# A change to a kernel

A Trainium2 kernel in Tile for eight cores. Each change is traced through the code before it is run; then its result is given, and at the end why.

## The inputs

From the reference program:

~~~python
D_MODEL = 2048
BATCH = 1
SEQ = 512
DEPTH = 1
CHUNK = 64
MIX_WIDTH = D_MODEL
SSM_WIDTH = MIX_WIDTH // 2
POOL_WIDTH = MIX_WIDTH - SSM_WIDTH
SSM_GROUP = 16
SSM_GROUPS = SSM_WIDTH // SSM_GROUP
SSM_STATE = 64
POOL_WINDOWS = (2, 4, 8, 16)
POOL_GROUPS = len(POOL_WINDOWS)
POOL_GROUP = POOL_WIDTH // POOL_GROUPS
D_FF = ((8 * D_MODEL // 3 + 255) // 256) * 256
EPS = 1e-6
DT_MIN = 1e-3
DT_MAX = 1e-1
kernel_name = "hybrid_s5_multiscale_pool_block"
_drawn_inputs = setup_float32
def setup_float32(seed: int = 0) -> dict:
    key = jax.random.key(0)
    ks = jax.random.split(key, 24)
    f32 = jnp.float32
    nrm = lambda k, shape, s: jax.random.normal(k, shape, f32) * s
    gain = lambda k, shape: 1.0 + 0.02 * jax.random.normal(k, shape, f32)
    G, P, H = SSM_GROUPS, SSM_STATE, SSM_GROUP
    lam_im0 = jnp.pi * jnp.arange(P, dtype=f32)
    return {
        "x": jax.random.normal(ks[0], (BATCH, SEQ, D_MODEL), f32),
        "norm_mix": gain(ks[1], (DEPTH, D_MODEL)),
        "w_in": nrm(ks[2], (DEPTH, D_MODEL, MIX_WIDTH), D_MODEL ** -0.5),
        "lambda_re": -0.5 + 0.01 * jax.random.normal(ks[3], (DEPTH, G, P), f32),
        "lambda_im": lam_im0 + 0.01 * jax.random.normal(ks[4], (DEPTH, G, P), f32),
        "log_step": jax.random.uniform(ks[5], (DEPTH, G), f32, math.log(DT_MIN), math.log(DT_MAX)),
        "b_re": nrm(ks[6], (DEPTH, G, P, H), (2.0 * H) ** -0.5),
        "b_im": nrm(ks[7], (DEPTH, G, P, H), (2.0 * H) ** -0.5),
        "c_re": nrm(ks[8], (DEPTH, G, H, P), (2.0 * P) ** -0.5),
        "c_im": nrm(ks[9], (DEPTH, G, H, P), (2.0 * P) ** -0.5),
        "d_skip": nrm(ks[10], (DEPTH, G, H), 1.0),
        "w_glu": nrm(ks[11], (DEPTH, SSM_WIDTH, SSM_WIDTH), SSM_WIDTH ** -0.5),
        "b_glu": nrm(ks[12], (DEPTH, SSM_WIDTH), 0.01),
        "w_pool": nrm(ks[13], (DEPTH, POOL_GROUPS, POOL_GROUP, POOL_GROUP), POOL_GROUP ** -0.5),
        "b_pool": nrm(ks[14], (DEPTH, POOL_GROUPS, POOL_GROUP), 0.01),
        "pool_scale": gain(ks[15], (DEPTH, POOL_WIDTH)),
        "w_out": nrm(ks[16], (DEPTH, MIX_WIDTH, D_MODEL), MIX_WIDTH ** -0.5),
        "norm_ffn": gain(ks[17], (DEPTH, D_MODEL)),
        "w_gate": nrm(ks[18], (DEPTH, D_MODEL, D_FF), D_MODEL ** -0.5),
        "w_up": nrm(ks[19], (DEPTH, D_MODEL, D_FF), D_MODEL ** -0.5),
        "w_down": nrm(ks[20], (DEPTH, D_FF, D_MODEL), D_FF ** -0.5),
        "norm_final": gain(ks[21], (D_MODEL,)),
    }
def setup_float32(seed=0):
    import zlib
    import numpy as np
    out = dict(_drawn_inputs(seed))
    spreads = {}
    factors = {'norm_mix': 4.434,
     'lambda_re': 64.0,
     'lambda_im': 31.0,
     'log_step': 31.904,
     'b_re': 43.608,
     'b_im': 44.04,
     'c_re': 43.84,
     'c_im': 43.552,
     'b_glu': 186.409,
     'b_pool': 8.0,
     'pool_scale': 5.025,
     'norm_ffn': 12.511,
     'norm_final': 21.157}
    for name, (base, spread) in spreads.items():
        noise = np.random.default_rng([zlib.crc32(name.encode()), seed]).standard_normal(out[name].shape)
        drawn = base * np.exp(spread * noise) if base else spread * noise
        out[name] = __import__('jax').numpy.asarray(drawn.astype(out[name].dtype))
    for name, factor in factors.items():
        out[name] = (out[name] * factor).astype(out[name].dtype)
    return out
def setup_inputs():
    return {k: jnp.asarray(v).astype(jnp.bfloat16) for k, v in setup_float32(0).items()}
~~~

## The kernel

This version passes the check below.

~~~python
from contextlib import ExitStack
import ml_dtypes
import numpy as np
import concourse.bass as bass
from concourse import mybir
F32 = mybir.dt.float32
BF = mybir.dt.bfloat16
ALU = mybir.AluOpType
ACT = mybir.ActivationFunctionType
AX = ("core_a", "core_b", "hbm")
NCH = 64
T = 8
L = 512
D = 2048
DFF = 704
EPS = 1e-6
TWO_PI = 6.283185307179586
C1 = 6.28125
C2 = float(np.float32(0.0019350051879882812))
C3 = TWO_PI - C1 - C2
MAGIC = 12582912.0
def input_shard_spec():
    g = (None, AX)
    return {
        "x": (None, AX, None),
        "w_out": (None, None, AX),
        "w_glu": (None, None, AX),
        "b_glu": g,
        "lambda_re": g + (None,),
        "lambda_im": g + (None,),
        "log_step": g,
        "b_re": g + (None, None),
        "b_im": g + (None, None),
        "c_re": g + (None, None),
        "c_im": g + (None, None),
        "d_skip": g + (None,),
        "norm_ffn": g,
        "w_gate": (None, None, AX),
        "w_up": (None, None, AX),
        "w_down": (None, AX, None),
    }
def _consts():
    p = np.arange(128)
    f = {}
    f["ident"] = np.eye(128)
    f["halves"] = p[:, None] % 64 == p[None, :] % 64
    f["tok"] = p[:, None] % 64 == np.arange(64)[None, :]
    gp = p // 64
    f["gp"] = np.stack([gp == 0, gp == 1, -1.0 * (gp == 0), -1.0 * (gp == 1)], 1)
    cg = (p // 16) % 2
    f["cg"] = np.stack([cg == 0, cg == 1], 1)
    f["mult"] = np.tile(np.concatenate([np.arange(8), 8.0 * np.arange(NCH), np.arange(9)]), (128, 1))
    f["sel"] = np.concatenate([(p[:, None] % 16 + 16 * h) == np.arange(32)[None, :] for h in range(2)], 1)
    f["bd"] = p[:, None] // 16 == p[None, :] // 16
    f["jsum"] = p[:, None] % 16 == p[None, :] % 16
    off, cols, n = {}, [], 0
    for k, v in f.items():
        off[k] = (n, n + v.shape[1])
        n += v.shape[1]
        cols.append(v.astype(np.float32))
    fc = np.concatenate(cols, 1).astype(ml_dtypes.bfloat16)
    band = np.zeros((8, 128, 176), ml_dtypes.bfloat16)
    for r in range(8):
        w = (2, 4, 8, 16)[r // 2]
        d = np.arange(144)[None, :] - p[:, None]
        full = np.where((d >= 0) & (d < w), 1.0 / w, 0.0) - (d == 0)
        band[r, :, 0:144] = full
        cnt = np.minimum(np.arange(1, 17), w)[None, :]
        first = np.where((d[:, :16] >= 0) & (d[:, :16] < w), 1.0 / cnt, 0.0) - (d[:, :16] == 0)
        hi = first.astype(ml_dtypes.bfloat16)
        band[r, :, 144:160] = hi
        band[r, :, 160:176] = first - hi.astype(np.float64)
    return fc, off, band.reshape(1024, 176)
def kernel(tc, ins, outs):
    nc = tc.nc
    mul, add, sub = ALU.mult, ALU.add, ALU.subtract
    fc_np, off, band_np = _consts()
    fc_d = nc.inline_tensor(fc_np, name="c_bf")
    band_d = nc.inline_tensor(band_np, name="c_band")
    V, G, S, P, TE = nc.vector, nc.gpsimd, nc.sync, nc.scalar, nc.tensor
    pools = {}
    def open_pool(name, kind="sbuf", **kw):
        es = ExitStack()
        p = es.enter_context((tc.sbuf_pool if kind == "sbuf" else tc.psum_pool)(name=name, bufs=1, **kw))
        pools[name] = p
        return p, es
    KEEP = set("sq wg wu w5 hT00 hT01 hT10 hT11 ho st_own st ff rff xr gfin fc vA vB ones mhalf ones_bf sts rt drt jsf".split())
    PA = set("xo xT_own0 xT_own1 xT0 xT1 xg0 xg1 w_in Zr0 Zi0 Zr1 Zi1 junk zm01 zm02 zm03 zm04 zm11 zm12 zm13 zm14 cnr cni bnr bni c20 c21 em chp chr chw smp smr smw vec vecb nmx".split())
    PB = set("wd part0 part1 part2 part3 recv0 recv1 recv2 recv3 yo0 yo1 yo2 yo3 fin0 fin1 fin2 fin3".split())
    PC = set("pl_own pl0 pl1 g_own gT0 gT1 y_own0 y_own1 yT0 yT1 t1 t2 zin z t3 t4 h320 h321 hg0 hg1 hb sg0 sg1".split())
    def t(name, shape, dt=F32, **kw):
        pool = "sb" if name in KEEP else "pa" if name in PA else "pb" if name in PB else "pc" if name in PC else "mid" if "ps2" not in pools else "pb"
        return pools[pool].tile(shape, dt, name=name, **kw)
    sb, es_sb = open_pool("sb")
    mid, es_mid = open_pool("mid")
    pa, es_pa = open_pool("pa")
    manual = ExitStack()
    manual.enter_context(tc.manual_schedule(engines={mybir.EngineType.SP, mybir.EngineType.PE, mybir.EngineType.DVE, mybir.EngineType.Activation, mybir.EngineType.Pool}))
    ones = t("ones", [128, 128])
    V.memset(ones[:], 1.0)
    mhalf = t("mhalf", [128, 4])
    V.memset(mhalf[:], -0.5)
    ones_bf = t("ones_bf", [128, 1], BF)
    V.memset(ones_bf[:], 1.0)
    xo = t("xo", [128, 1024], BF)
    for h, q in ((0, S), (1, P)):
        q.dma_start(out=xo[64 * h:64 * h + 64, :], in_=ins["x"][0, :, 1024 * h:1024 * h + 1024])
    fc = t("fc", [128, fc_np.shape[1]], BF)
    G.dma_start(out=fc[:, 0:407], in_=fc_d[:, 0:407])
    nmx = t("nmx", [16, 128], BF)
    P.dma_start(out=nmx[:], in_=ins["norm_mix"][0].rearrange("(k p) -> k p", p=128))
    vec = t("vec", [12, 128], BF)
    ls = t("ls", [4, 2], BF)
    P.dma_start(out=ls[:], in_=ins["log_step"][0].rearrange("(q g) -> q g", g=2))
    G.dma_start(out=vec[4:8, :], in_=ins["lambda_re"][0].rearrange("(q g) p -> q (g p)", g=2))
    G.dma_start(out=vec[8:12, :], in_=ins["lambda_im"][0].rearrange("(q g) p -> q (g p)", g=2))
    warm = t("warm", [128, 1])
    P.activation(warm[:], ones[:, 0:1], ACT.Exp)
    vecb = t("vecb", [20, 128], BF)
    G.dma_start(out=vecb[0:8, :], in_=ins["b_pool"][0].rearrange("k (e p) -> (k e) p", p=128))
    G.dma_start(out=vecb[8:16, :], in_=ins["pool_scale"][0].rearrange("(k p) -> k p", p=128))
    G.dma_start(out=vecb[16:18, :], in_=ins["norm_ffn"][0].rearrange("(k p) -> k p", p=128))
    G.dma_start(out=vecb[18:19, :], in_=ins["b_glu"][:, :])
    G.dma_start(out=vecb[19:20, :], in_=ins["d_skip"][0].rearrange("g h -> (g h)").unsqueeze(0))
    pid = S.partition_id()
    w_in = t("w_in", [128, 16, 2, 128], BF)
    wsrc = ins["w_in"][0].rearrange("(k p) n -> p k n", p=128)
    S.dma_start(out=w_in[:, :, 0, :], in_=wsrc[:, :, bass.ds(pid * 128, 128)])
    cf = {k: fc[:, a:b] for k, (a, b) in off.items()}
    ident, sel = cf["ident"], cf["sel"]
    cn = [t("cnr", [128, 64], BF), t("cni", [128, 64], BF)]
    bn = [t("bnr", [128, 4, 16], BF), t("bni", [128, 4, 16], BF)]
    for i, nm in enumerate(("re", "im")):
        S.dma_start(out=bn[i][:], in_=ins["b_" + nm][0].rearrange("(q g) p h -> (g p) q h", g=2))
    for i, nm in enumerate(("re", "im")):
        S.dma_start(out=cn[i][:], in_=ins["c_" + nm][0].rearrange("g h p -> (g h) p"))
    S.dma_start(out=fc[:, 407:], in_=fc_d[:, 407:])
    wv_load = S.dma_start(out=w_in[:, :, 1, :], in_=wsrc[:, :, bass.ds(pid * 128 + 1024, 128)])
    band = t("band", [128, 176], BF)
    S.dma_start(out=band[:], in_=band_d[bass.ds(pid * 128, 128), :])
    wp = t("wp", [128, 8, 256], BF)
    S.dma_start(out=wp[:], in_=ins["w_pool"][0].rearrange("k (e p) d -> p (k e) d", p=128))
    w_out = t("w_out", [128, 16, 256], BF)
    S.dma_start(out=w_out[:, 8:16], in_=ins["w_out"][0, 1024:2048].rearrange("(k p) n -> p k n", p=128))
    w_glu = t("w_glu", [128, 8, 128], BF)
    S.dma_start(out=w_glu[:], in_=ins["w_glu"][0].rearrange("(k p) n -> p k n", p=128))
    S.dma_start(out=w_out[:, 0:8], in_=ins["w_out"][0, 0:1024].rearrange("(k p) n -> p k n", p=128))
    wg = t("wg", [128, 16, DFF], BF)
    wu = t("wu", [128, 16, DFF], BF)
    w5 = t("w5", [128, 16, 128], BF)
    chain, depth = [], [4]
    def wload(out, in_):
        d = S.dma_start(out=out, in_=in_)
        if len(chain) >= depth[0]:
            tc.add_manual_dep(d.ins, chain[-depth[0]].ins.name, mybir.DependencyInfo(mybir.DependencyClass.Sync, mybir.DependencyReason.DATA), reason="pace")
        chain.append(d)
        return d
    def wsub(nm):
        return ins[nm][0].rearrange("(R e p) n -> p R e n", p=128, e=2)
    def pieces(c0, c1):
        return [(w[:].rearrange("p (R e) n -> p R e n", e=2)[:, R:R + 2, e, c0:c1], wsub(nm)[:, R:R + 2, e, c0:c1]) for e in range(2) for R in range(0, 8, 2) for w, nm in ((wg, "w_gate"), (wu, "w_up"))]
    block = pieces(0, 384)
    for p_ in block[:7]:
        wload(*p_)
    xT_own = [t(f"xT_own{i}", [128, 512], BF) for i in range(2)]
    xT = [t(f"xT{i}", [128, 8, 512], BF) for i in range(2)]
    xr = t("xr", [128, 8, 2, 64], BF)
    hT = [[t(f"hT{i}{k}", [128, 8, 256], BF) for k in range(2)] for i in range(2)]
    ho = t("ho", [128, 8, 8, 16], BF)
    st_own, st = t("st_own", [128, 4]), t("st", [128, 8, 4])
    state = {}
    def collective(shared, n):
        es = ExitStack()
        state["cc"] = es.enter_context(tc.collective(replica_groups=[list(range(8))], shared_outs=[x[:] for x in shared], sems=n))
        state["sems"] = list(state["cc"].sems)
        return es
    def send(dst, src, **kw):
        cc, sem = state["cc"], state["sems"].pop(0)
        inc = cc.remote_dma_broadcast_einops(dst, src, remote_sem=sem, **kw)
        cc.wait_inc(sem, inc, acquire=[dst])
    AGP = "R p f -> S p R f"
    ps, es_ps = open_pool("ps1", "psum")
    cc1 = collective([xT[0], xT[1], xr], 3)
    def r(shape, dt=F32, name="r"):
        return ps.tile(shape, dt, name=name, tag="r", bufs=2)
    def h2(shape, dt=F32, name="h2"):
        return ps.tile(shape, dt, name=name, tag="h2", bufs=2)
    gpf = t("gpf", [128, 6])
    V.tensor_copy(gpf[:, 0:4], cf["gp"])
    V.tensor_copy(gpf[:, 4:6], cf["cg"])
    rho = t("rho", [128, 2, 4, NCH])
    G.memset(rho[:, :, :, 0:1], 0.0)
    junk = t("junk", [128, 1024], BF)
    ssx = t("ssx", [128, 2])
    P.activation(junk[:, 0:512], xo[:, 0:512], ACT.Square, scale=float(D) ** -0.5, accum_out=ssx[:, 0:1])
    halves = t("halves", [128, 128])
    V.tensor_copy(halves[:], cf["halves"])
    V.scalar_tensor_tensor(junk[:, 512:1024], xo[:, 512:1024], 1.0 / D, xo[:, 512:1024], mul, mul, accum_out=ssx[:, 1:2])
    gps = h2([128, 16], BF)
    TE.transpose(gps[:], nmx[:], ident[0:16, 0:16])
    tps = []
    def flip(i):
        tp = r([128, 4, 128], BF)
        for kk in range(4):
            TE.transpose(tp[:, kk, :], xo[:, 512 * i + 128 * kk:512 * i + 128 * kk + 128], ident)
        tps.append(tp[:].rearrange("p k (h t) -> p k h t", h=2))
    flip(0)
    pss = h2([128, 512])
    TE.matmul(pss[:, 0:2], halves[:], ssx[:], start=True, stop=True)
    flip(1)
    gm = t("gm", [128, 16])
    V.tensor_copy(gm[:], gps[:])
    V.tensor_copy(vec[0:4, :].rearrange("q (g p) -> q g p", g=2), ls[:].unsqueeze(2).to_broadcast([4, 2, 64]))
    ms = t("ms", [128, 1])
    pss1 = t("pss1", [128, 1])
    V.tensor_copy(pss1[:], pss[:, 1:2])
    V.scalar_tensor_tensor(ms[:], pss[:, 0:1], EPS, pss1[:], add, add)
    r64 = t("r64", [128, 1])
    G.tensor_tensor(r64[:], ms[:], mhalf[:, 0:1], ALU.pow)
    xraw = t("xraw", [128, 16, 64], BF)
    xg = [t(f"xg{i}", [128, 4, 2, 64]) for i in range(2)]
    gmv = gm[:].rearrange("p (h i k) -> p i k h", h=2, i=2)
    def gained(i):
        V.tensor_tensor(xg[i][:], tps[i], gmv[:, i].unsqueeze(3).to_broadcast([128, 4, 2, 64]), mul)
        P.copy(xraw[:].rearrange("p (h i k) t -> p i k h t", h=2, i=2)[:, i], tps[i])
    gained(0)
    vps = h2([128, 12], BF)
    TE.transpose(vps[:], vec[:], ident[0:12, 0:12])
    dr = t("dr", [128, 64])
    V.tensor_scalar(dr[:], cf["tok"], r64[:], 0.5, mul, mul)
    vA = t("vA", [128, 12])
    V.tensor_copy(vA[:], vps[:])
    lam_r, lam_i = vA[:, 4:8], vA[:, 8:12]
    step = t("step", [128, 4])
    P.activation(step[:], vA[:, 0:4], ACT.Exp)
    lq, l2, inv = t("lq", [128, 4]), t("l2", [128, 4]), t("inv", [128, 4])
    are, th = t("are", [128, 4]), t("th", [128, 4])
    a0, _ = off["mult"]
    em = t("em", [128, 4, 9])
    n0, fr = t("n0", [128, 4]), t("fr", [128, 4])
    def chain1():
        V.tensor_tensor(lq[:], lam_r, lam_r, mul)
        V.tensor_tensor(l2[:], lam_i, lam_i, mul)
        V.tensor_tensor(th[:], lam_i, step[:], mul)
        V.tensor_tensor(are[:], lam_r, step[:], mul)
        V.tensor_scalar(n0[:], th[:], 1.0 / TWO_PI, MAGIC, mul, add)
        V.tensor_tensor(em[:], are[:].unsqueeze(2).to_broadcast([128, 4, 9]), fc[:, a0 + 72:a0 + 81].unsqueeze(1).to_broadcast([128, 4, 9]), mul)
        P.activation(em[:], em[:], ACT.Exp)
    def chain2():
        V.tensor_scalar(n0[:], n0[:], -MAGIC, None, add)
        V.tensor_tensor(lq[:], lq[:], l2[:], add)
        V.scalar_tensor_tensor(fr[:], n0[:], -C1, th[:], mul, add)
        V.reciprocal(inv[:], lq[:])
        V.scalar_tensor_tensor(fr[:], n0[:], -C2, fr[:], mul, add)
    def trig_args(nm, n, mcol, meanwhile=None):
        fl, rn, w = (t(nm + x, [128, 2, 4, n]) for x in "prw")
        V.scalar_tensor_tensor(fl[:, 0], fr[:].unsqueeze(2).to_broadcast([128, 4, n]), 1.0 / TWO_PI, fc[:, mcol:mcol + n].unsqueeze(1).to_broadcast([128, 4, n]), mul, mul)
        if meanwhile:
            meanwhile()
        V.tensor_scalar(fl[:, 1], fl[:, 0], 0.25, None, add)
        V.tensor_scalar(rn[:], fl[:], MAGIC, -MAGIC, add, add)
        V.tensor_tensor(w[:], fl[:], rn[:], sub)
        return w
    def trig_vals(nm, n, w):
        o = t(nm + "o", [128, 2, 4, n])
        P.activation(o[:], w[:], ACT.Sin, scale=6.283185)
        return o
    chain1()
    prx = h2([128, 512])
    TE.matmul(prx[:, 0:64], ones[:], dr[:], start=True, stop=True)
    wsc = ps.tile([128, 4, 512], F32, name="wsc", tag="psB")
    for _ in range(11):
        TE.matmul(wsc[:, 0], ident, xo[:, 0:512], start=True, stop=True)
    rbc = prx[:, 0:64].unsqueeze(1).to_broadcast([128, 8, 64])
    def scaled(i):
        xs = V.tensor_tensor(xT_own[i][:].rearrange("p (k t) -> p k t", t=64), xg[i][:].rearrange("p k h t -> p (k h) t"), rbc, mul)
        send(xT[i][:], xT_own[i][:], repeat=AGP)
        return xs
    scaled(0)
    chain2()
    sm = trig_args("sm", 8, a0, lambda: V.tensor_tensor(xg[1][:], tps[1], gmv[:, 1].unsqueeze(3).to_broadcast([128, 4, 2, 64]), mul))
    scs = trig_vals("sm", 8, sm)
    P.copy(xraw[:].rearrange("p (h i k) t -> p i k h t", h=2, i=2)[:, 1], tps[1])
    xs = scaled(1)
    send(xr[:], xraw[:].rearrange("d (S m) t -> d S m t", m=2), rearrange="R d S m t -> S d R m t")
    tc.add_manual_dep(wv_load.ins, xs.ins.name, mybir.DependencyInfo(mybir.DependencyClass.Sync, mybir.DependencyReason.DATA), reason="pace")
    pr, pi = t("pr", [128, 4, 8]), t("pi", [128, 4, 8])
    V.tensor_tensor(pr[:], em[:, :, 0:8], scs[:, 1], mul)
    V.tensor_tensor(pi[:], em[:, :, 0:8], scs[:, 0], mul)
    M = [t("Mr", [128, 4, 2]), t("Mi", [128, 4, 2])]
    nr = t("nr", [128, 4])
    qa = [t(f"qa{i}", [128, 4]) for i in range(4)]
    V.tensor_scalar(nr[:], pr[:, :, 1], -1.0, None, add)
    V.tensor_tensor(qa[1][:], pi[:, :, 1], lam_i, mul)
    V.tensor_tensor(qa[2][:], pi[:, :, 1], lam_r, mul)
    V.tensor_tensor(qa[0][:], nr[:], lam_r, mul)
    V.tensor_tensor(qa[3][:], nr[:], lam_i, mul)
    V.tensor_tensor(qa[0][:], qa[0][:], qa[1][:], add)
    V.tensor_tensor(qa[2][:], qa[2][:], qa[3][:], sub)
    V.tensor_tensor(M[0][:, :, 0], qa[0][:], inv[:], mul)
    V.tensor_tensor(M[1][:, :, 0], qa[2][:], inv[:], mul)
    Yc, CT = [t("Yr", [128, 4, 16]), t("Yi", [128, 4, 16])], []
    G.tensor_copy(M[0][:, :, 1], pr[:, :, 1])
    G.tensor_copy(M[1][:, :, 1], pi[:, :, 1])
    ZM = [[t(f"ZM{i}{k}", [128, 8, 4, 2, 16], BF) for k in range(2)] for i in range(2)]
    def cmul(E1, E2, out_r, out_i, ar, ai, br, bi, shape, nm):
        p1, p2, p3, p4 = (t(nm + x, shape) for x in "1234")
        if E1 is E2:
            E1.tensor_tensor(p1[:], ar, br, mul)
            E1.tensor_tensor(p2[:], ai, bi, mul)
            E1.tensor_tensor(out_r, p1[:], p2[:], sub)
            E1.tensor_tensor(p3[:], ar, bi, mul)
            E1.tensor_tensor(p4[:], ai, br, mul)
            E1.tensor_tensor(out_i, p3[:], p4[:], add)
            return
        E2.tensor_tensor(p3[:], ar, bi, mul)
        E1.tensor_tensor(p1[:], ar, br, mul)
        E1.tensor_tensor(p2[:], ai, bi, mul)
        E2.tensor_tensor(p4[:], ai, br, mul)
        E1.tensor_tensor(out_r, p1[:], p2[:], sub)
        E2.tensor_tensor(out_i, p3[:], p4[:], add)
    def zpart(E_, k, yv, masked):
        X = [t(f"Xr{k}", [128, 4, 16]), t(f"Xi{k}", [128, 4, 16])]
        Z = [t(f"Zr{k}", [128, 8, 4, 16], BF), t(f"Zi{k}", [128, 8, 4, 16], BF)]
        mb = [m[:, :, k].unsqueeze(2).to_broadcast([128, 4, 16]) for m in M]
        cmul(E_, E_, X[0][:], X[1][:], mb[0], mb[1], yv[0], yv[1], [128, 4, 16], f"xm{k}")
        pb = [p_[:].rearrange("p q l -> p l q").unsqueeze(3).to_broadcast([128, 8, 4, 16]) for p_ in (pr, pi)]
        xq = [x[:].unsqueeze(1).to_broadcast([128, 8, 4, 16]) for x in X]
        cmul(E_, G, Z[0][:], Z[1][:], pb[0], pb[1], xq[0], xq[1], [128, 8, 4, 16], f"zm{k}")
        def split(i):
            for gp in range(2):
                m = gpf[:, gp + (2 if (i and k) else 0):][:, 0:1]
                masked(ZM[i][k][:, :, :, gp, :].rearrange("p l q h -> p (l q) h"), Z[i][:].rearrange("p l q c -> p (l q) c"), m)
        if E_ is V:
            split(0)
            split(1)
        return split
    vbp = r([128, 20], BF)
    TE.transpose(vbp[:], vecb[:], ident[0:20, 0:20])
    vB = t("vB", [128, 20])
    V.tensor_copy(vB[:], vbp[:])
    bpool, pscale, gffn, bglu, dsk = vB[:, 0:8], vB[:, 8:16], vB[:, 16:18], vB[:, 18:19], vB[:, 19:20]
    c2s = [t(f"c2{i}", [128, 2, 64], BF) for i in range(2)]
    for i, c2 in enumerate(c2s):
        for gp in range(2):
            P.activation(c2[:, gp], cn[i][:], ACT.Copy, scale=gpf[:, 4 + gp:5 + gp])
    zpart(V, 0, [bn[0][:], bn[1][:]], lambda o, x, m: V.tensor_scalar(o, x, m, None, mul))
    chw = trig_args("ch", NCH, a0 + 8)
    def flip_c():
        for ci, c2 in enumerate(c2s):
            cps = r([128, 128], BF)
            TE.transpose(cps[:], c2[:].rearrange("p g s -> p (g s)"), ident)
            ct = t(f"CT{ci}", [128, 128], BF)
            P.activation(ct[:], cps[:], ACT.Copy, scale=1.0 if ci == 0 else -1.0)
            CT.append(ct)
    def xk(i, kk, h):
        return xT[i][:].rearrange("p R (k h t) -> p R k h t", k=4, h=2)[:, :, kk, h, :]
    order = [(i, kk, h) for i in range(2) for kk in range(4) for h in range(2)]
    u = t("u", [128, 512], BF)
    pu = h2([128, 512])
    for n, (i, kk, h) in enumerate(order):
        if n == 8:
            flip_c()
        TE.matmul(pu[:], w_in[:, 8 * h + 4 * i + kk, 0, :], xk(i, kk, h), start=(n == 0), stop=(n == 15))
    P.copy(u[:], pu[:])
    WT = t("WT", [128, 2, 8, 128], BF)
    for i in range(2):
        wps = r([128, 8, 128], BF)
        for l in range(8):
            TE.transpose(wps[:, l, :], ZM[i][0][:, l].rearrange("p q g h -> p (q g h)"), ident)
        P.copy(WT[:, i], wps[:])
    cho = trig_vals("ch", NCH, chw)
    sinc, cosc = cho[:, 0], cho[:, 1]
    Kb = t("Kb", [128, 8, 128], BF)
    bdb = cf["bd"].unsqueeze(1).to_broadcast([128, 4, 128])
    for hf in range(2):
        kps = h2([128, 4, 128])
        for l in range(4):
            for i in range(2):
                TE.matmul(kps[:, l, :], ZM[i][0][:, 4 * hf + l].rearrange("p q g h -> p (q g h)"), CT[i][:], start=(i == 0), stop=(i == 1))
        if hf == 0:
            k0 = t("k0", [128, 128])
            V.tensor_tensor(k0[:], kps[:, 0, :], cf["bd"], mul)
            V.scalar_tensor_tensor(Kb[:, 0, :], ident, dsk, k0[:], mul, add)
            V.tensor_tensor(Kb[:, 1:4], kps[:, 1:4], bdb[:, 0:3], mul)
        else:
            V.tensor_tensor(Kb[:, 4:8], kps[:], bdb, mul)
    P.copy(rho[:, :, :, 1:NCH], em[:, :, 8:9].unsqueeze(1).to_broadcast([128, 2, 4, NCH - 1]))
    psB = ps.tile([128, 4, 512], F32, name="psB", tag="psB")
    u8 = u[:].rearrange("p (c s) -> p c s", s=T)
    for s_ in range(8):
        for i in range(2):
            for q in range(4):
                TE.matmul(psB[:, q, 64 * i:64 * i + 64], WT[32 * q:32 * q + 32, i, 7 - s_, :], u8[32 * q:32 * q + 32, :, s_], start=(s_ == 0 and i == 0), stop=(s_ == 7 and i == 1), tile_position=(32 * q, 0), skip_group_check=True)
    P.activation(warm[:], ones[:, 0:1], ACT.Gelu)
    for i in range(2):
        cv = CT[i][:].rearrange("p (q g h) -> p q g h", q=4, g=2)
        G.tensor_tensor(Yc[i][:], cv[:, :, 0], cv[:, :, 1], add)
    G.tensor_scalar(Yc[1][:], Yc[1][:], -1.0, None, mul)
    split1 = zpart(G, 1, [Yc[0][:], Yc[1][:]], lambda o, x, m: P.activation(o, x, ACT.Copy, scale=m))
    split1(0)
    pv = h2([128, 512])
    for n, (i, kk, h) in enumerate(order):
        TE.matmul(pv[:], w_in[:, 8 * h + 4 * i + kk, 1, :], xk(i, kk, h), start=(n == 0), stop=(n == 15))
    vT = t("vT", [128, 512], BF)
    P.copy(vT[:], pv[:])
    yps = h2([128, 64, 8])
    def lags(ls):
        for l in ls:
            TE.matmul(yps[:, :, l:8], Kb[:, l, :], u8[:, :, 0:8 - l], start=(l == 0), stop=False, skip_group_check=True)
    lags(range(4))
    vtp = r([128, 4, 128], BF)
    for a in range(4):
        TE.transpose(vtp[:, a, :], vT[:, 128 * a:128 * a + 128], ident)
    lags(range(4, 8))
    v_sb = t("v_sb", [128, 4, 128], BF)
    P.copy(v_sb[:], vtp[:])
    split1(1)
    cc1.close()
    es_pa.close()
    es_pc = open_pool("pc", reuse_waits="tile")[1]
    pl_own, pl = t("pl_own", [128, 512], BF), [t(f"pl{i}", [128, 8, 256], BF) for i in range(2)]
    g_own = t("g_own", [128, 512], BF)
    gT = [t(f"gT{i}", [128, 8, 256], BF) for i in range(2)]
    y_own = [t(f"y_own{i}", [128, 256], BF) for i in range(2)]
    yT = [t(f"yT{i}", [128, 8, 256], BF) for i in range(2)]
    hg = [t(f"hg{i}", [128, 2, 256], BF) for i in range(2)]
    hb = t("hb", [128, 2, 512], BF)
    cc2 = collective([*pl, *gT, *yT, *hT[0], *hT[1], ho], 11)
    bri = psB[:, :, 0:128].rearrange("p q (i c) -> p i q c", i=2)
    cb = cosc.unsqueeze(1).to_broadcast([128, 2, 4, NCH])
    sbb = sinc.unsqueeze(1).to_broadcast([128, 2, 4, NCH])
    t1, t2 = t("t1", [128, 2, 4, NCH]), t("t2", [128, 2, 4, NCH])
    for i in range(2):
        V.tensor_tensor(t1[:, i], bri[:, i], cosc, mul)
        V.tensor_tensor(t2[:, i], bri[:, i], sinc, mul)
    zin = t("zin", [128, 2, 4, NCH])
    V.tensor_tensor(zin[:, 0], t1[:, 0], t2[:, 1], add)
    V.tensor_tensor(zin[:, 1], t1[:, 1], t2[:, 0], sub)
    z = t("z", [128, 2, 4, NCH])
    V.tensor_tensor_scan(z[:].rearrange("p i q c -> p (i q c)"), rho[:].rearrange("p i q c -> p (i q c)"), zin[:].rearrange("p i q c -> p (i q c)"), 0.0, mul, add)
    t3, t4 = t("t3", [128, 2, 4, NCH]), t("t4", [128, 2, 4, NCH])
    V.tensor_tensor(t3[:], z[:], cb, mul)
    V.tensor_tensor(t4[:], z[:], sbb, mul)
    Sx = [t("Sr", [128, 4, NCH], BF), t("Si", [128, 4, NCH], BF)]
    V.tensor_tensor(Sx[0][:], t3[:, 0], t4[:, 1], sub)
    V.tensor_tensor(Sx[1][:], t3[:, 1], t4[:, 0], add)
    pp = r([128, 512])
    TE.matmul(pp[:, 0:16], v_sb[:, 0, :], band[:, 144:160], start=True, stop=False, skip_group_check=True)
    TE.matmul(pp[:, 0:16], v_sb[:, 0, :], band[:, 160:176], start=False, stop=False, skip_group_check=True)
    TE.matmul(pp[:, 16:144], v_sb[:, 0, :], band[:, 16:144], start=False, stop=False, skip_group_check=True)
    for a in range(1, 4):
        n = min(144, 512 - 128 * a)
        TE.matmul(pp[:, 128 * a:128 * a + n], v_sb[:, a, :], band[:, 0:n], start=False, stop=(a == 3), skip_group_check=True)
    V.tensor_copy(pl_own[:], pp[:])
    def send_pool(hf):
        send(pl[hf][:], pl_own[:, 256 * hf:256 * hf + 256], repeat=AGP)
    send_pool(0)
    for tt in range(8):
        for i in range(2):
            for q in range(4):
                TE.matmul(yps[32 * q:32 * q + 32, 1:64, tt], ZM[i][1][:, tt, q].rearrange("p g h -> p (g h)"), Sx[i][:, q, 0:63], start=False, stop=(tt == 7 and i == 1), tile_position=(0, 32 * q), skip_group_check=True)
    yf = yps[:].rearrange("p c s -> p (c s)")
    for hf in range(2):
        P.activation(g_own[:, 256 * hf:256 * hf + 256], yf[:, 256 * hf:256 * hf + 256], ACT.Gelu)
        send(gT[hf][:], g_own[:, 256 * hf:256 * hf + 256], repeat=AGP)
    wpT = t("wpT", [128, 4, 2, 256], BF)
    def flip_pool(k, dt_):
        tp = r([128, 256], BF)
        for ct in range(2):
            TE.transpose(tp[:, 128 * ct:128 * ct + 128], wp[:, 2 * k + ct, 128 * dt_:128 * dt_ + 128], ident)
        if dt_:
            P.activation(wpT[:, k, dt_], tp[:], ACT.Copy, scale=pscale[:, 2 * k + dt_:2 * k + dt_ + 1])
        else:
            V.tensor_scalar(wpT[:, k, dt_], tp[:], pscale[:, 2 * k + dt_:2 * k + dt_ + 1], None, mul)
    for k in range(8):
        flip_pool(k // 2, k % 2)
    wf = t("wf", [128, 8, 256], BF)
    for k in range(4):
        fp = r([128, 2, 256])
        for ct in range(2):
            for dt_ in range(2):
                TE.matmul(fp[:, ct], wpT[:, k, dt_, 128 * ct:128 * ct + 128], w_out[:, 8 + 2 * k + dt_, :], start=(dt_ == 0 and ct == 0), stop=(dt_ == 1), skip_group_check=True)
        V.tensor_copy(wf[:, 2 * k:2 * k + 2], fp[:])
    bs = t("bs", [128, 8], BF)
    G.tensor_tensor(bs[:], bpool, pscale, mul)
    bp = r([128, 512])
    for kt in range(2):
        for k in range(8):
            TE.matmul(bp[:, kt:kt + 1], w_out[:, 8 + k, 128 * kt:128 * kt + 128], bs[:, k:k + 1], start=(k == 0), stop=(k == 7))
    bpo = t("bpo", [128, 2])
    V.tensor_copy(bpo[:], bp[:, 0:2])
    def hpool(hf):
        for kt in range(2):
            for k in range(8):
                TE.matmul(H[hf][kt][:], wf[:, k, 128 * kt:128 * kt + 128], pl[hf][:, k, :], start=(k == 0), stop=False, skip_group_check=True)
    H = [[h2([128, 256], name=f"H0{kt}") for kt in range(2)], None]
    ylast = []
    def glu(hf):
        pg = r([128, 256])
        for k in range(8):
            TE.matmul(pg[:], w_glu[:, k, :], gT[hf][:, k, :], start=(k == 0), stop=(k == 7))
        sg = t(f"sg{hf}", [128, 256])
        P.activation(sg[:], pg[:], ACT.Sigmoid, bias=bglu)
        yl = V.tensor_tensor(y_own[hf][:], sg[:], g_own[:, 256 * hf:256 * hf + 256], mul)
        send(yT[hf][:], y_own[hf][:], repeat=AGP)
        ylast.append(yl)
    send_pool(1)
    glu(0)
    glu(1)
    for n, p_ in enumerate(block[7:12]):
        d = wload(*p_)
        if n == 0:
            tc.add_manual_dep(d.ins, ylast[-1].ins.name, mybir.DependencyInfo(mybir.DependencyClass.Sync, mybir.DependencyReason.DATA), reason="pace")
    hpool(0)
    h32 = [t(f"h32{i}", [128, 2, 256]) for i in range(2)]
    sq = t("sq", [128, 2, 512], BF)
    for hf in range(2):
        if hf:
            H[1] = [r([128, 256], name=f"H1{kt}") for kt in range(2)]
            hpool(1)
        ts_ = slice(256 * hf, 256 * hf + 256)
        for kt in range(2):
            for k in range(8):
                TE.matmul(H[hf][kt][:], w_out[:, k, 128 * kt:128 * kt + 128], yT[hf][:, k, :], start=False, stop=(k == 7), skip_group_check=True)
            V.scalar_tensor_tensor(h32[hf][:, kt].rearrange("p (R t) -> p R t", t=64), H[hf][kt][:].rearrange("p (R t) -> p R t", t=64), bpo[:, kt:kt + 1], xr[:].rearrange("p R k t -> p k R t")[:, kt, 4 * hf:4 * hf + 4], add, add)
            hgi = V.tensor_scalar(hg[hf][:, kt], h32[hf][:, kt], gffn[:, kt:kt + 1], None, mul)
            send(hT[hf][kt][:], hg[hf][:, kt], repeat=AGP)
            hlast = hgi
            G.tensor_copy(hb[:, kt, ts_], h32[hf][:, kt])
            P.activation(sq[:, kt, ts_], h32[hf][:, kt], ACT.Square)
    send(ho[:], hb[:].rearrange("d k (a S p) -> d (k a) S p", a=4, S=8), rearrange="R d m S p -> S d R m p")
    cc2.close()
    es_ps.close()
    es_pc.close()
    es_mid.close()
    ps, es_ps = open_pool("ps2", "psum", reuse_waits="tile")
    es_pb = open_pool("pb", reuse_waits="tile")[1]
    depth[0] = 6
    for n, p_ in enumerate(block[12:] + pieces(384, DFF)):
        d = wload(*p_)
        if n == 0:
            tc.add_manual_dep(d.ins, hlast.ins.name, mybir.DependencyInfo(mybir.DependencyClass.Sync, mybir.DependencyReason.DATA), reason="pace")
    gfin = t("gfin", [128, 256], BF)
    for b in range(8):
        S.dma_start(out=gfin[16 * b:16 * b + 16, :], in_=ins["norm_final"][256 * b:256 * b + 256].unsqueeze(0).to_broadcast([16, 256]))
    wd = t("wd", [128, 6, D], BF)
    for k in range(5):
        wload(wd[:, k], ins["w_down"][0, 128 * k:128 * k + 128])
    wload(wd[0:64, 5], ins["w_down"][0, 640:704])
    G.memset(wd[64:128, 5], 0.0)
    part = [t(f"part{a}", [128, D], BF) for a in range(4)]
    recv = [t(f"recv{a}", [128, D], BF) for a in range(4)]
    yo = [t(f"yo{a}", [128, 256], BF) for a in range(4)]
    fin = [t(f"fin{a}", [128, 8, 256], BF) for a in range(4)]
    hop = t("hop", [128, 8, 8, 32], BF)
    G.memset(hop[:], 0.0)
    cc3 = collective([st, *recv, *fin], 10)
    def f(shape, dt=F32):
        return ps.tile(shape, dt, name="f", tag="f", bufs=6)
    ff = t("ff", [128, 6, 512], BF)
    G.memset(ff[64:128, 5], 0.0)
    rff = t("rff", [128, 512])
    def products(hf, groups, hooks=None):
        tiles, step = {}, 0
        for js in groups:
            tiles.update({j: f([128, 2, 256]) for j in js})
            for kt in range(2):
                for R in range(8):
                    if hooks and step in hooks:
                        hooks[step]()
                    step += 1
                    k = 2 * R + kt
                    st_, sp_ = (kt == 0 and R == 0), (kt == 1 and R == 7)
                    rhs = hT[hf][kt][:, R, :]
                    for j in js:
                        for e, w in ((0, wg), (1, wu)):
                            if j < 5:
                                TE.matmul(tiles[j][:, e], w[:, k, 128 * j:128 * j + 128], rhs, start=st_ and e == 0, stop=sp_, skip_group_check=True)
                            elif e == 0:
                                TE.matmul(tiles[j][:, 0], w5[:, k, :], rhs, start=st_, stop=sp_, skip_group_check=True)
        return tiles
    def gated(hf, tiles):
        ts_ = slice(256 * hf, 256 * hf + 256)
        for j in tiles:
            n = 128 if j < 5 else 64
            gp_ = tiles[j][0:n, 0]
            up_ = tiles[j][:, 1] if j < 5 else tiles[j][64:128, 0]
            gs = pools["pb"].tile([128, 256], F32, name="gs", bufs=3)
            us = pools["pb"].tile([128, 256], F32, name="us", bufs=3)
            sl = pools["pb"].tile([128, 256], F32, name="sl", bufs=3)
            V.tensor_tensor(gs[0:n], gp_, rff[0:n, ts_], mul)
            P.activation(sl[0:n], gs[0:n], ACT.Silu)
            V.tensor_tensor(us[0:n], up_, rff[128 - n:128, ts_], mul)
            G.tensor_tensor(ff[0:n, j, ts_], sl[0:n], us[0:n], mul)
    drt = t("drt", [128, 4, 128])
    def stats():
        stp = f([128, 512])
        for a in range(4):
            for kt in range(2):
                TE.matmul(stp[:, a:a + 1], sq[:, kt, 128 * a:128 * a + 128], ones_bf[:], start=(kt == 0), stop=(kt == 1))
        V.tensor_copy(st_own[:], stp[:, 0:4])
        send(st[:], st_own[:], repeat=AGP)
        sts, rt = t("sts", [128, 4]), t("rt", [128, 4])
        V.tensor_reduce(sts[:], st[:].rearrange("p R a -> p a R"), mybir.AxisListType.X, add)
        V.tensor_scalar(sts[:], sts[:], 1.0 / D, EPS, mul, add)
        G.tensor_tensor(rt[:], sts[:], mhalf[:], ALU.pow)
        V.tensor_tensor(drt[:], cf["ident"].unsqueeze(1).to_broadcast([128, 4, 128]), rt[:].unsqueeze(2).to_broadcast([128, 4, 128]), mul)
    def spread():
        rps = ps.tile([128, 512], F32, name="m", tag="m", bufs=2)
        TE.matmul(rps[:], ones[:], drt[:].rearrange("p a t -> p (a t)"), start=True, stop=True)
        V.tensor_copy(rff[:], rps[:])
        gated(0, first)
        for e, w in ((0, wg), (1, wu)):
            V.tensor_copy(w5[:, :, 64 * e:64 * e + 64], w[:, :, 640:704])
    first = products(0, [(0, 1, 2)], {4: stats})
    gated(0, products(0, [(3, 4), (5,)], {4: spread}))
    gated(1, products(1, [(0, 1, 2)]))
    for h in range(2):
        G.tensor_copy(hop[:].rearrange("d (j h) m c -> d h j m c", h=2)[:, h, :, :, 16 * h:16 * h + 16], ho[:].rearrange("d (j h) m c -> d h j m c", h=2)[:, h])
    gated(1, products(1, [(3, 4, 5)]))
    jsf = t("jsf", [128, 128])
    V.tensor_copy(jsf[:], cf["jsum"])
    yas, sss = {}, {}
    def down(a, j):
        pd = f([128, 512])
        for k in range(6):
            TE.matmul(pd[:], ff[:, k, 128 * a:128 * a + 128], wd[:, k, 512 * j:512 * j + 512], start=(k == 0), stop=(k == 5))
        o = 512 * j
        if a == 3 and j == 3:
            P.copy(part[a][:, o:o + 256], pd[:, 0:256])
            V.tensor_copy(part[a][:, o + 256:o + 512], pd[:, 256:512])
        elif j % 2:
            P.copy(part[a][:, o:o + 512], pd[:])
        else:
            V.tensor_copy(part[a][:, o:o + 512], pd[:])
        if a == 3 and j % 2:
            send(recv[a][:, 1024 * (j // 2):1024 * (j // 2) + 1024], part[a][:, 1024 * (j // 2):1024 * (j // 2) + 1024], rearrange="R (S p) f -> S (R p) f")
        elif j == 3:
            send(recv[a][:], part[a][:], rearrange="R (S p) f -> S (R p) f")
    def resid(a):
        ya = yas[a] = ps.tile([128, 256], F32, name="m", tag="m", bufs=2)
        for kt in range(2):
            for h in range(2):
                for j in range(4):
                    TE.matmul(ya[32 * j:32 * j + 32, 128 * kt:128 * kt + 128], hop[:, 2 * j + h, 4 * kt + a, :], ident, start=(kt == 0 and h == 0), stop=False, tile_position=(0, 32 * j), skip_group_check=True)
    def reduce(a):
        ya = yas[a]
        for h in range(2):
            for j in range(4):
                o = 512 * j + 256 * h
                TE.matmul(ya[32 * j:32 * j + 32, :], sel[:, 32 * h:32 * h + 32], recv[a][:, o:o + 256], start=False, stop=(h == 1), tile_position=(0, 32 * j), skip_group_check=True)
        jk = pools["pb"].tile([128, 256], BF, name="jk", bufs=2)
        ss = sss[a] = t(f"ss{a}", [128, 1])
        P.activation(jk[:], ya[:], ACT.Square, scale=float(D) ** -0.5, accum_out=ss[:])
    def final(a):
        ya = yas[a]
        sp = f([128, 512])
        TE.matmul(sp[:, 0:1], jsf[:], sss[a][:], start=True, stop=True)
        mf, rf = t(f"mf{a}", [128, 1]), t(f"rf{a}", [128, 1])
        V.tensor_scalar(mf[:], sp[:, 0:1], EPS, None, add)
        G.tensor_tensor(rf[:], mf[:], mhalf[:, 0:1], ALU.pow)
        V.scalar_tensor_tensor(yo[a][:], ya[:], rf[:], gfin[:], mul, mul)
        send(fin[a][:], yo[a][:], repeat=AGP)
        for b in range(8):
            q = P if a == 3 and b % 2 else S
            q.dma_start(out=outs[0][0, 128 * a:128 * a + 128, 256 * b:256 * b + 256].rearrange("(R p) n -> p R n", p=16), in_=fin[a][16 * b:16 * b + 16])
    resid(0)
    for a in range(4):
        for j in range(4):
            if j == 1 and a >= 2:
                final(a - 2)
            if j == 2 and a >= 1:
                resid(a)
            if j == 3 and a >= 1:
                reduce(a - 1)
            down(a, j)
    final(2)
    reduce(3)
    final(3)
    cc3.close()
    manual.close()
    es_pb.close()
    es_ps.close()
    es_sb.close()
~~~

## The check

Each version is built for the chip and then run in the instruction-level simulator with its race detector on. The run must end, and the outputs must be finite and agree with the reference within bounds. A version can fail by a data race, a semaphore race, a deadlock, NaN or inf, wrong values, a read of memory that it has not written, or a refusal by the build. The simulator fills memory that was never written with NaN and refuses most reads of bytes that still belong to an earlier tile. Tile gives a tile its slot at its first write; tiles of one tag take their slots in the order in which the code first writes them, while other ready work may be reordered; a deadlock over slots is found when the kernel is built.

## Change 1, to the kernel above

~~~diff
--- before.py
+++ after.py
@@ -85,7 +85,7 @@
         pools[name] = p
         return p, es
     KEEP = set("sq wg wu w5 hT00 hT01 hT10 hT11 ho st_own st ff rff xr gfin fc vA vB ones mhalf ones_bf sts rt drt jsf".split())
-    PA = set("xo xT_own0 xT_own1 xT0 xT1 xg0 xg1 w_in Zr0 Zi0 Zr1 Zi1 junk zm01 zm02 zm03 zm04 zm11 zm12 zm13 zm14 cnr cni bnr bni c20 c21 em chp chr chw smp smr smw vec vecb nmx".split())
+    PA = set("xo xT_own0 xT_own1 xT0 xT1 xg0 xg1 w_in Zr0 Zi0 junk zm01 zm02 zm03 zm04 zm11 zm12 zm13 zm14 cnr cni bnr bni c20 c21 em chp chr chw smp smr smw vec vecb nmx".split())
     PB = set("wd part0 part1 part2 part3 recv0 recv1 recv2 recv3 yo0 yo1 yo2 yo3 fin0 fin1 fin2 fin3".split())
     PC = set("pl_own pl0 pl1 g_own gT0 gT1 y_own0 y_own1 yT0 yT1 t1 t2 zin z t3 t4 h320 h321 hg0 hg1 hb sg0 sg1".split())
     def t(name, shape, dt=F32, **kw):
@@ -134,12 +134,12 @@
         S.dma_start(out=bn[i][:], in_=ins["b_" + nm][0].rearrange("(q g) p h -> (g p) q h", g=2))
     for i, nm in enumerate(("re", "im")):
         S.dma_start(out=cn[i][:], in_=ins["c_" + nm][0].rearrange("g h p -> (g h) p"))
+    wp = t("wp", [128, 8, 256], BF)
+    S.dma_start(out=wp[:], in_=ins["w_pool"][0].rearrange("k (e p) d -> p (k e) d", p=128))
     S.dma_start(out=fc[:, 407:], in_=fc_d[:, 407:])
     wv_load = S.dma_start(out=w_in[:, :, 1, :], in_=wsrc[:, :, bass.ds(pid * 128 + 1024, 128)])
     band = t("band", [128, 176], BF)
     S.dma_start(out=band[:], in_=band_d[bass.ds(pid * 128, 128), :])
-    wp = t("wp", [128, 8, 256], BF)
-    S.dma_start(out=wp[:], in_=ins["w_pool"][0].rearrange("k (e p) d -> p (k e) d", p=128))
     w_out = t("w_out", [128, 16, 256], BF)
     S.dma_start(out=w_out[:, 8:16], in_=ins["w_out"][0, 1024:2048].rearrange("(k p) n -> p k n", p=128))
     w_glu = t("w_glu", [128, 8, 128], BF)
@@ -269,8 +269,13 @@
     prx = h2([128, 512])
     TE.matmul(prx[:, 0:64], ones[:], dr[:], start=True, stop=True)
     wsc = ps.tile([128, 4, 512], F32, name="wsc", tag="psB")
-    for _ in range(11):
-        TE.matmul(wsc[:, 0], ident, xo[:, 0:512], start=True, stop=True)
+    def warm_up(n):
+        for _ in range(n):
+            TE.matmul(wsc[:, 0], ident, xo[:, 0:512], start=True, stop=True)
+    warm_up(6)
+    vbp = h2([128, 20], BF)
+    TE.transpose(vbp[:], vecb[:], ident[0:20, 0:20])
+    warm_up(5)
     rbc = prx[:, 0:64].unsqueeze(1).to_broadcast([128, 8, 64])
     def scaled(i):
         xs = V.tensor_tensor(xT_own[i][:].rearrange("p (k t) -> p k t", t=64), xg[i][:].rearrange("p k h t -> p (k h) t"), rbc, mul)
@@ -281,6 +286,9 @@
     sm = trig_args("sm", 8, a0, lambda: V.tensor_tensor(xg[1][:], tps[1], gmv[:, 1].unsqueeze(3).to_broadcast([128, 4, 2, 64]), mul))
     scs = trig_vals("sm", 8, sm)
     P.copy(xraw[:].rearrange("p (h i k) t -> p i k h t", h=2, i=2)[:, 1], tps[1])
+    vB = t("vB", [128, 20])
+    P.copy(vB[:], vbp[:])
+    bpool, pscale, gffn, bglu, dsk = vB[:, 0:8], vB[:, 8:16], vB[:, 16:18], vB[:, 18:19], vB[:, 19:20]
     xs = scaled(1)
     send(xr[:], xraw[:].rearrange("d (S m) t -> d S m t", m=2), rearrange="R d S m t -> S d R m t")
     tc.add_manual_dep(wv_load.ins, xs.ins.name, mybir.DependencyInfo(mybir.DependencyClass.Sync, mybir.DependencyReason.DATA), reason="pace")
@@ -327,25 +335,18 @@
         pb = [p_[:].rearrange("p q l -> p l q").unsqueeze(3).to_broadcast([128, 8, 4, 16]) for p_ in (pr, pi)]
         xq = [x[:].unsqueeze(1).to_broadcast([128, 8, 4, 16]) for x in X]
         cmul(E_, G, Z[0][:], Z[1][:], pb[0], pb[1], xq[0], xq[1], [128, 8, 4, 16], f"zm{k}")
-        def split(i):
-            for gp in range(2):
+        def split(i, gps=(0, 1), masked=masked):
+            for gp in gps:
                 m = gpf[:, gp + (2 if (i and k) else 0):][:, 0:1]
                 masked(ZM[i][k][:, :, :, gp, :].rearrange("p l q h -> p (l q) h"), Z[i][:].rearrange("p l q c -> p (l q) c"), m)
         if E_ is V:
             split(0)
             split(1)
         return split
-    vbp = r([128, 20], BF)
-    TE.transpose(vbp[:], vecb[:], ident[0:20, 0:20])
-    vB = t("vB", [128, 20])
-    V.tensor_copy(vB[:], vbp[:])
-    bpool, pscale, gffn, bglu, dsk = vB[:, 0:8], vB[:, 8:16], vB[:, 16:18], vB[:, 18:19], vB[:, 19:20]
     c2s = [t(f"c2{i}", [128, 2, 64], BF) for i in range(2)]
     for i, c2 in enumerate(c2s):
         for gp in range(2):
             P.activation(c2[:, gp], cn[i][:], ACT.Copy, scale=gpf[:, 4 + gp:5 + gp])
-    zpart(V, 0, [bn[0][:], bn[1][:]], lambda o, x, m: V.tensor_scalar(o, x, m, None, mul))
-    chw = trig_args("ch", NCH, a0 + 8)
     def flip_c():
         for ci, c2 in enumerate(c2s):
             cps = r([128, 128], BF)
@@ -353,14 +354,27 @@
             ct = t(f"CT{ci}", [128, 128], BF)
             P.activation(ct[:], cps[:], ACT.Copy, scale=1.0 if ci == 0 else -1.0)
             CT.append(ct)
+    flip_c()
+    for i in range(2):
+        cv = CT[i][:].rearrange("p (q g h) -> p q g h", q=4, g=2)
+        G.tensor_tensor(Yc[i][:], cv[:, :, 0], cv[:, :, 1], add)
+    G.tensor_scalar(Yc[1][:], Yc[1][:], -1.0, None, mul)
+    zpart(V, 0, [bn[0][:], bn[1][:]], lambda o, x, m: V.tensor_scalar(o, x, m, None, mul))
+    chw = trig_args("ch", NCH, a0 + 8)
+    wpT = t("wpT", [128, 4, 2, 256], BF)
+    def flip_pool(k, dt_):
+        tp = r([128, 256], BF)
+        for ct in range(2):
+            TE.transpose(tp[:, 128 * ct:128 * ct + 128], wp[:, 2 * k + ct, 128 * dt_:128 * dt_ + 128], ident)
+        P.activation(wpT[:, k, dt_], tp[:], ACT.Copy, scale=pscale[:, 2 * k + dt_:2 * k + dt_ + 1])
     def xk(i, kk, h):
         return xT[i][:].rearrange("p R (k h t) -> p R k h t", k=4, h=2)[:, :, kk, h, :]
     order = [(i, kk, h) for i in range(2) for kk in range(4) for h in range(2)]
     u = t("u", [128, 512], BF)
     pu = h2([128, 512])
     for n, (i, kk, h) in enumerate(order):
-        if n == 8:
-            flip_c()
+        if 0 < n < 6:
+            flip_pool((n - 1) // 2, (n - 1) % 2)
         TE.matmul(pu[:], w_in[:, 8 * h + 4 * i + kk, 0, :], xk(i, kk, h), start=(n == 0), stop=(n == 15))
     P.copy(u[:], pu[:])
     WT = t("WT", [128, 2, 8, 128], BF)
@@ -393,10 +407,9 @@
             for q in range(4):
                 TE.matmul(psB[:, q, 64 * i:64 * i + 64], WT[32 * q:32 * q + 32, i, 7 - s_, :], u8[32 * q:32 * q + 32, :, s_], start=(s_ == 0 and i == 0), stop=(s_ == 7 and i == 1), tile_position=(32 * q, 0), skip_group_check=True)
     P.activation(warm[:], ones[:, 0:1], ACT.Gelu)
-    for i in range(2):
-        cv = CT[i][:].rearrange("p (q g h) -> p q g h", q=4, g=2)
-        G.tensor_tensor(Yc[i][:], cv[:, :, 0], cv[:, :, 1], add)
-    G.tensor_scalar(Yc[1][:], Yc[1][:], -1.0, None, mul)
+    for k in range(5, 8):
+        flip_pool(k // 2, k % 2)
+    spare = []
     split1 = zpart(G, 1, [Yc[0][:], Yc[1][:]], lambda o, x, m: P.activation(o, x, ACT.Copy, scale=m))
     split1(0)
     pv = h2([128, 512])
@@ -415,7 +428,8 @@
     lags(range(4, 8))
     v_sb = t("v_sb", [128, 4, 128], BF)
     P.copy(v_sb[:], vtp[:])
-    split1(1)
+    split1(1, (0,))
+    spare.append(lambda: split1(1, (1,), lambda o, x, m: V.tensor_scalar(o, x, m, None, mul)))
     cc1.close()
     es_pa.close()
     es_pc = open_pool("pc", reuse_waits="tile")[1]
@@ -445,6 +459,7 @@
     Sx = [t("Sr", [128, 4, NCH], BF), t("Si", [128, 4, NCH], BF)]
     V.tensor_tensor(Sx[0][:], t3[:, 0], t4[:, 1], sub)
     V.tensor_tensor(Sx[1][:], t3[:, 1], t4[:, 0], add)
+    spare[0]()
     pp = r([128, 512])
     TE.matmul(pp[:, 0:16], v_sb[:, 0, :], band[:, 144:160], start=True, stop=False, skip_group_check=True)
     TE.matmul(pp[:, 0:16], v_sb[:, 0, :], band[:, 160:176], start=False, stop=False, skip_group_check=True)
@@ -455,7 +470,6 @@
     V.tensor_copy(pl_own[:], pp[:])
     def send_pool(hf):
         send(pl[hf][:], pl_own[:, 256 * hf:256 * hf + 256], repeat=AGP)
-    send_pool(0)
     for tt in range(8):
         for i in range(2):
             for q in range(4):
@@ -464,17 +478,6 @@
     for hf in range(2):
         P.activation(g_own[:, 256 * hf:256 * hf + 256], yf[:, 256 * hf:256 * hf + 256], ACT.Gelu)
         send(gT[hf][:], g_own[:, 256 * hf:256 * hf + 256], repeat=AGP)
-    wpT = t("wpT", [128, 4, 2, 256], BF)
-    def flip_pool(k, dt_):
-        tp = r([128, 256], BF)
-        for ct in range(2):
-            TE.transpose(tp[:, 128 * ct:128 * ct + 128], wp[:, 2 * k + ct, 128 * dt_:128 * dt_ + 128], ident)
-        if dt_:
-            P.activation(wpT[:, k, dt_], tp[:], ACT.Copy, scale=pscale[:, 2 * k + dt_:2 * k + dt_ + 1])
-        else:
-            V.tensor_scalar(wpT[:, k, dt_], tp[:], pscale[:, 2 * k + dt_:2 * k + dt_ + 1], None, mul)
-    for k in range(8):
-        flip_pool(k // 2, k % 2)
     wf = t("wf", [128, 8, 256], BF)
     for k in range(4):
         fp = r([128, 2, 256])
@@ -505,13 +508,10 @@
         yl = V.tensor_tensor(y_own[hf][:], sg[:], g_own[:, 256 * hf:256 * hf + 256], mul)
         send(yT[hf][:], y_own[hf][:], repeat=AGP)
         ylast.append(yl)
+    send_pool(0)
+    glu(0)
     send_pool(1)
-    glu(0)
     glu(1)
-    for n, p_ in enumerate(block[7:12]):
-        d = wload(*p_)
-        if n == 0:
-            tc.add_manual_dep(d.ins, ylast[-1].ins.name, mybir.DependencyInfo(mybir.DependencyClass.Sync, mybir.DependencyReason.DATA), reason="pace")
     hpool(0)
     h32 = [t(f"h32{i}", [128, 2, 256]) for i in range(2)]
     sq = t("sq", [128, 2, 512], BF)
@@ -537,7 +537,7 @@
     ps, es_ps = open_pool("ps2", "psum", reuse_waits="tile")
     es_pb = open_pool("pb", reuse_waits="tile")[1]
     depth[0] = 6
-    for n, p_ in enumerate(block[12:] + pieces(384, DFF)):
+    for n, p_ in enumerate(block[7:] + pieces(384, DFF)):
         d = wload(*p_)
         if n == 0:
             tc.add_manual_dep(d.ins, hlast.ins.name, mybir.DependencyInfo(mybir.DependencyClass.Sync, mybir.DependencyReason.DATA), reason="pace")
~~~

### Trace

1. The hunks, in order.
 - `PA` loses `Zr1 Zi1`, so `t` puts both in `mid`.
 - The `wp` tile and its load move ahead of the second `fc` load and `wv_load` on the SP queue.
 - Warm-up is split 6 + 5, with `vbp` (tag `h2`, formerly `r`) transposed between.
 - `vB` is now copied by `P`, before `scaled(1)`.
 - `split` gains `gps` and `masked`; the old `vbp`/`vB` lines go.
 - `flip_c` and `Yc` move before `zpart(V, 0, ...)`.
 - `flip_pool` 0..4 go inside the `pu` loop, 5..7 after the Gelu warm; all copies run on `P`.
 - The last split half becomes `spare`, run on `V` after `Sx`.
 - `send_pool(0)` moves to just before `glu(0)`, and `send_pool(1)` between the two glus.
 - The `block[7:12]` loads merge into the post-`cc2` loop.

2. Do `Zr1`/`Zi1` outlive their pool? `spare[0]()` runs after `es_pa.close()` and reads `Z[1]` of k=1, that is `Zi1`. The name is in none of KEEP, PA, PB, PC and `ps2` is not open when it is created, so it lies in `mid`, closed only after `cc2.close()`. The lambda otherwise reads `gpf` and writes `ZM11`, neither listed in PA or PC: also `mid`. `Zr1` is read only by `split1(0)`. The late read is of live bytes.

3. Does the space still fit? Each Z tile is 8*4*16*2 = 1024 B, so `mid` gains 2048 B and `pa` loses 2048 B. While `pa` is open the total is the same. With `pc` open the sum grows 2 KiB: `pc` is about 50 KB (24.5 KB of gathered tiles, 12 KB of t1..t4/zin/z, the rest), while `pa` is near 60 KB (16 KB `xT`, 16 KB zm products, 8 KB `w_in`, 6 KB `ch*`, and others). The peak therefore remains the `pa` phase.

4. Are the `h2` slots free without a cycle? Order of first writes: gps, pss, vps, prx, vbp, pu, over two slots. vbp takes the slot of vps, whose only reader `V.tensor_copy(vA[:], vps[:])` precedes the prx inputs on the machine's path and needs nothing from PE after vps. pu takes the slot of prx, released by the second `scaled` on V; that V work needs `xg[1]`, `tps[1]` and prx. The first kps takes vbp's slot after `P.copy(vB[:], vbp[:])`. On `P` that copy follows the Sin and the second xraw copy, neither of which waits for PE work after vbp. No wait points backward.

5. Are vbp's bytes right? `vecb` rows 0:8, 8:16, 16:18, 18, 19 are loaded by five DMAs issued earlier, so all 20 rows have writers. `ident` lies in columns 0:128 of `fc`, in the first load. The transpose output is 128 x 20. `vB` is fp32, written before `dsk`, `pscale`, `bglu` and `gffn` are read. ScalarE may read bf16 from PSUM as the Trainium skill's PSUM page states. `wsc` is in its own psB banks, so the split warm-up shares no bank with vbp.

6. Does the moved `flip_c` block anything? Tag `r`: tp0, tp1, cps0, cps1, then five tps. cps0 needs tps[0] released by the first `xg` multiply and `P.copy`; cps1 needs tps[1] released likewise. Both releases come before the c2s activations in P's order and before the zpart work on V. Then ct needs cps, and cps2-style transposes need c2 from P, emitted earlier. `Yc` on G waits for `CT`; G's zm0 products follow it, V waits for those, and neither PE nor P waits for V's zpart before `CT` is made. There is only delay.

7. Does the pool flip inside the open pu group hurt? Trips: n=1 gives (0,0), n=2 (0,1), n=3 (1,0), n=5 (2,0); later k=5,6,7 give (2,1), (3,0), (3,1). All eight slices of `wpT` are written once. A start-flag transpose clears bits of its own bank only, per the PSUM page of the Trainium skill; tp is in an `r` bank and pu in an `h2` bank, so the sum is untouched. Tp number 3 waits for P's copy of number 1, which needs `pscale` from `vB`, already earlier on P. P reaches `P.copy(u...)` only after these copies, in emitted order. The next two `wps` tiles take slots the same way.

8. Could `wp` arrive too late, or SP block? `wp` is now issued before `wv_load`, whose wait is on `xs`. `xs` does not use any PE flip. `fc[:, 407:]` holds sel, bd, jsum (407 = 128+128+64+4+2+81), first read at `Kb`; the load still precedes the `wv_load` wait.

9. Is the split arithmetic unchanged? `split1(1, (0,))` uses `gpf` column 2 on P, and the spare uses gp=1, column 3, on V: the same negative masks. The default `masked=masked` binds the zpart argument. The write of `ZM11` for gp=1 is emitted before the `tt` loop that reads it, so the tracked dependency orders the matmuls after it. The two engines write disjoint gp columns, with SBUF on both sides of the V operation and a scalar pointer on all partitions from 0.

10. Do the sends still match? `cc2` has 11 semaphores: gT0, gT1, pl0, yT0, pl1, yT1, four hT, ho makes 11, one each, the same on each core. `pl_own` is written before both pool sends. yT0 depends on gT0 only, and gT goes first on every core, so no core needs a later send to make an earlier one. `hpool(0)` follows and waits for `pl[0]`. H00 and H01 take the slots of pv and yps, read by `vT` and the Gelus earlier. The `r` sequence pp, fp x4, bp, pg, pg, H10, H11 has every reader emitted before the reuse.

11. Are all weight pieces loaded? `block` has 16 pieces; 0:7 early, `block[7:]` late, then 16 more: none lost. At the first late load `chain` has 7 entries and depth is 6, so `chain[-6]` exists. The removed `ylast` wait paced only those loads; their destinations `wg`/`wu` are in `sb`, have no earlier contents and are read only by `products`, through tracked writes. This closes as a shift in time.

12. Weighing. No fault was met. The riskiest new access is the V read of `Zi1` after `pa` is closed and overlaid by `pc`; removing `Zr1 Zi1` from `PA` closes it. The `r` and `h2` sequences show no cycle. The forecast is that the version will pass, with residual doubt on the slot order.

Verdict before the run: it passes the check (chance of passing: 88 in 100).

### Result

The version passed the check.

## Why change 1 passed

A near version deadlocked:

~~~text
concourse.bass_interp.DeadlockException: Deadlock detected!
Core 0, ins I-594, BassTilePoolBoundary (release boundary of pool pa) from kernel.py::434 deadlocked waiting for instruction I-632, InstTensorScalarPtr from kernel.py::432 to complete in instruction I-594
Core 0, ins I-594, BassTilePoolBoundary (release boundary of pool pa) from kernel.py::434 deadlocked waiting for instruction I-1888, BassTileRelease from test.py::541 to start in instruction I-594
Core 0, ins I-595, BassTilePoolBoundary (alloc boundary of pool pc) from kernel.py::84 deadlocked waiting for instruction I-594, BassTilePoolBoundary (release boundary of pool pa) from kernel.py::434 to start in instruction I-595
[cut]
~~~

From that version to this one:

~~~diff
--- before.py
+++ after.py
@@ -86,5 +86,5 @@
         return p, es
     KEEP = set("sq wg wu w5 hT00 hT01 hT10 hT11 ho st_own st ff rff xr gfin fc vA vB ones mhalf ones_bf sts rt drt jsf".split())
-    PA = set("xo xT_own0 xT_own1 xT0 xT1 xg0 xg1 w_in Zr0 Zi0 Zr1 Zi1 junk zm01 zm02 zm03 zm04 zm11 zm12 zm13 zm14 cnr cni bnr bni c20 c21 em chp chr chw smp smr smw vec vecb nmx".split())
+    PA = set("xo xT_own0 xT_own1 xT0 xT1 xg0 xg1 w_in Zr0 Zi0 junk zm01 zm02 zm03 zm04 zm11 zm12 zm13 zm14 cnr cni bnr bni c20 c21 em chp chr chw smp smr smw vec vecb nmx".split())
     PB = set("wd part0 part1 part2 part3 recv0 recv1 recv2 recv3 yo0 yo1 yo2 yo3 fin0 fin1 fin2 fin3".split())
     PC = set("pl_own pl0 pl1 g_own gT0 gT1 y_own0 y_own1 yT0 yT1 t1 t2 zin z t3 t4 h320 h321 hg0 hg1 hb sg0 sg1".split())
~~~

The change is riskiest where `spare[0]()` runs after `es_pa.close()` and `pc` opens. The spare reads `Zi1` on VectorE, emitted after `t1` to `t4` and `zin`, `z`, which lie in `pc`. Removing `Zr1 Zi1` from `PA` puts `Zi1` in `mid`, which closes after `cc2.close()`, so closing `pa` need not wait for the spare.

The near version differs only in that `PA` line, with `Zi1` in `pa`. Its message prints that the `pa` release boundary I-594 waits for I-632, an InstTensorScalarPtr, to complete, and that the `pc` alloc boundary I-595 waits for I-594. I-632 is the spare's `V.tensor_scalar`: by the diff of change 1, line 432 is the `spare.append(lambda: ...)` line and line 434 is `es_pa.close()`. The closing edge is cut from the message and is read from the code: on VectorE, under `manual_schedule`, the spare is emitted behind the work on `pc` tiles, and that work needs I-595.

The rule that decides comes from the message, which shows a pool boundary waiting for a late accessor, and from the code's pool list and emission order. In the old kernel `split1(1)` ran whole before `es_pa.close()`, so the same placement was safe there.

The trace in hindsight. The forecast was right. Step 2 decided it: `Zi1` is in no listed pool, so it lies in `mid`. It argued live bytes, though, and left out the boundary cycle that the near run shows.

Step 4 is false in "precedes the prx inputs": `dr`, the prx matmul's right operand, is written on V just before the `vA` copy that reads vps. The slot argument survives.

Step 11 is false in "read only by `products`": `spread` also copies columns 640:704 of `wg` and `wu` into `w5`. That read is tracked too.

Step 8 is false in "`xs` does not use any PE flip": `xs` reads `xg[1]`, which is made from `tps[1]`, and `flip(1)` writes that on PE. It holds only for `flip_c` and `flip_pool`, so the SP queue is still not blocked by them. Step 7's list of trips leaves out n=4, which gives (1,1); its total of eight slices is right.

The recounted numbers stand: 407 columns, 11 semaphores, 16 + 16 pieces, `chain[-6]` with 7 entries. The pass settles the slot-order doubt of step 12 for the build and the simulator; no run on a chip is shown.

To carry over. When an instruction is moved past a pool's close, check every tile that it reads or writes for membership in that pool, and whether the same engine's earlier work needs the pool opened next.
